# A change to a kernel

A Trainium2 kernel in raw Bass. Each change is traced through the code before it is run; then its result is given, and at the end why.

## The inputs

From the reference program:

~~~python
D_MODEL = 1024
BATCH = 1
SEQ = 256
DEPTH = 1
CHUNK = 64
D_MIX = 2 * D_MODEL
SSD_WIDTH = D_MIX // 2
SSD_HEAD_DIM = 64
SSD_HEADS = SSD_WIDTH // SSD_HEAD_DIM
SSD_GROUPS = 2
SSD_HPG = SSD_HEADS // SSD_GROUPS
SSD_STATE = 128
SSD_CONV = 4
SSD_CONV_CH = SSD_WIDTH + 2 * SSD_GROUPS * SSD_STATE
SC_WIDTH = D_MIX - SSD_WIDTH
SC_GROUP_DIM = 64
SC_GROUPS = SC_WIDTH // SC_GROUP_DIM
SC_CONV = 3
IN_COLS = SSD_WIDTH + SSD_CONV_CH + SSD_HEADS + 3 * SC_WIDTH
N_EXPERT_GROUPS = 4
EXPERTS_PER_GROUP = 8
N_EXPERTS = N_EXPERT_GROUPS * EXPERTS_PER_GROUP
TOP_K_IN_GROUP = 2
D_FF_EXPERT = D_MODEL // 2
EXPERT_BLOCK = 128
EPS = 1e-6
DEPTH_2 = 4
N_MIXERS = 3
N_FOX_LAYERS = (DEPTH_2 + 2) // 3
N_GLA_LAYERS = (DEPTH_2 + 1) // 3
N_GDN_LAYERS = DEPTH_2 // 3
RMS_EPS = 1e-6
FOX_HEADS = 8
FOX_HEAD_DIM = D_MODEL // FOX_HEADS
FOX_WIDTH = FOX_HEADS * FOX_HEAD_DIM
FOX_BLOCK = 128
FOX_FGATE_BIAS = 3.0
FOX_IN_DIM = 4 * FOX_WIDTH + FOX_HEADS
GLA_HEADS = 4
GLA_RANK = 16
def setup_inputs(seed=0):
    out = dict(first_inputs(seed))
    for name, value in second_inputs(seed + 1).items():
        if name != "x":
            out[name + "_2"] = value
    return out
def setup_inputs(seed=0):
    import zlib
    import numpy as np
    out = dict(_drawn_inputs(seed))
    spreads = {}
    factors = {'fox_q_gain_2': 8.0, 'fox_k_gain_2': 8.0, 'gla_o_gain_2': 4.555, 'gdn_o_gain_2': 5.685}
    for name, (base, spread) in spreads.items():
        noise = np.random.default_rng([zlib.crc32(name.encode()), seed]).standard_normal(out[name].shape)
        drawn = base * np.exp(spread * noise) if base else spread * noise
        out[name] = jnp.asarray(drawn.astype(out[name].dtype))
    for name, factor in factors.items():
        out[name] = (out[name] * factor).astype(out[name].dtype)
    return out
~~~

## The kernel

This version passes the check below. Parts that the changes do not touch are left out, as marked.

~~~python
from contextlib import ExitStack
import concourse.bass as bass
from concourse import mybir
F32 = mybir.dt.float32
F32R = mybir.dt.float32r
I32 = mybir.dt.int32
ALU = mybir.AluOpType
ACT = mybir.ActivationFunctionType
AX = mybir.AxisListType
P = 128
T = 256
NT = T // P
# ... lines 13 to 19 left out
UNITS = 4
UNIT = SLOT // UNITS
# ... lines 22 to 24 left out
FOX_H = 8
# ... lines 26 to 59 left out
UNIT_BASE, PAIR_BASE, _n, _m = {}, {}, 0, 0
for _l in LAYERS:
    UNIT_BASE[_l] = _n
    UNIT_BASE[_l + "_out"] = _n + UNITS * PROJ_BLOCKS[_l]
    _n += UNITS * (PROJ_BLOCKS[_l] + 2 * OUT_GROUPS[_l])
# ... lines 65 to 81 left out
ROW_USE = {"ssd": 1, "fox0": 2, "gdn": 3, "fox1": 4}
# ... lines 83 to 102 left out
def build(nc, x_in, norm_mix, w_in, ssd_conv_w, ssd_conv_b, dt_bias, a_log, d_skip, ssd_norm, sc_conv_w,
# ... lines 104 to 107 left out
    with ctx:
        def sb(name, shape, dt=F32):
            return ctx.enter_context(nc.sbuf_tensor(name, shape, dt))
        def sem(name):
            return ctx.enter_context(nc.semaphore(name))
        ring = sb("ring", [P, SLOTS, SLOT])
        x_res = sb("x_res", [P, NT, D])
        hn = sb("hn", [P, NT, D])
        hnT = sb("hnT", [P, KD, T])
# ... lines 117 to 121 left out
        spare = sb("spare", [P, 2 * KD * T + 2 * PARTS * UNIT])
        cm = sb("cm", [P, 44, T])
        vtm = sb("vtm", [P, NT, D])
        sq = sb("sq", [P, 2, 4, T])
        onehot = sb("onehot", [P, 32])
        colsel64 = sb("colsel64", [P, 8, 16])
        ident = sb("ident", [P, P])
        ones = sb("ones", [P, P])
        qgain = sb("qgain", [P, 1])
        upper = sb("upper", [P, P])
        supper = sb("supper", [P, P])
        slower = sb("slower", [P, P])
        upper64 = sb("upper64", [P, P])
        negmask = sb("negmask", [P, 2, P])
        iota_i = sb("iota_i", [P, CAP], I32)
        iota = sb("iota", [P, CAP])
        vec = sb("vec", [P, 2 * P])
        ss = sb("ss", [P, 12])
        w_dt = sb("w_dt", [P, KD, SSD_H])
        w_f = sb("w_f", [P, 2, KD, FOX_H])
        w_low = sb("w_low", [P, KD, 16])
        w_ab = sb("w_ab", [P, KD, 16])
        w_rt = sb("w_rt", [P, KD, NG + NE])
        w_gup = sb("w_gup", [16, BLK])
        g_ffn = sb("g_ffn", [P, KD // 2, 2])
        cols = sb("cols", [16, 8])
        ncols = sb("ncols", [16, 2])
        dsk = sb("dsk", [P, 8])
        heads = sb("heads", [P, 3, 2 * 16])
        rows = sb("rows", [16, 4, T])
        tok = sb("tok", [P, 8, 16])
        count_i = sb("count_i", [1, 1], I32)
        bank = [ctx.enter_context(nc.psum_tensor(f"bank{i}", [P, 512], F32)) for i in range(8)]
        cmf = cm[:].rearrange("p a b -> p (a b)")
        hnTf = hnT[:].rearrange("p a b -> p (a b)")
        def tiles(a, n, inner=T):
            return cmf[:, a * T:(a + n) * T].rearrange("p (n i) -> p n i", i=inner)
        def b2(i):
            return bank[i][:].rearrange("p (a b) -> p a b", b=T)
        def b4(i):
            return bank[i][:].rearrange("p (a b) -> p a b", b=P)
        s = {n: sem(n) for n in (
# ... lines 164 to 168 left out
            "hnT_high", "hnT_own", "hnT_split", "high_ready", "low_ready", "unit_done", "proj_copied", "small_done",
# ... lines 170 to 172 left out
            "row_arg", "qk_ready", "row_ln", "row_ready", "row_turned", "col_ready",
# ... lines 174 to 188 left out
        earlier = sb("earlier", [P, 8, 8])
        def column(r, R):
            return onehot[:, 15 - r:15 - r + R]
        def row_of(r, R, n=P):
            return ident[0:R, r:r + 1].to_broadcast([R, n])
# ... lines 194 to 217 left out
        f_banks = (0, 1, 4)
# ... lines 219 to 234 left out
        def released(n):
            for l in LAYERS:
                b = RING_BASE[l]
                if b <= n < b + PROJ_BLOCKS[l] + 2 * OUT_GROUPS[l]:
                    return s["low_ready"], UNIT_BASE[l] + UNITS * (n - b + 1)
            e = n - RING_BASE["moe"]
            return s["ring_used"], e + 1 + (EXTRA if e >= SLOTS else 0)
        def unit_of(u):
            for l in LAYERS:
                i, m = (u - UNIT_BASE[l]) // UNITS, (u - UNIT_BASE[l]) % UNITS
# ... lines 245 to 252 left out
        def bank_units(layer, b):
            if KINDS[layer][b // 2] == "channels":
                return UNIT_BASE[layer] + 2 * b + 2
            return UNIT_BASE[layer] + UNITS * (b // 2 + 1)
# ... lines 257 to 292 left out
        def _(sp):
            def by_chunks(w):
                return w.rearrange("(c p) n -> p c n", p=P)
            late = ((w_f[:, 0], by_chunks(fox_w_in[0][:, 4 * D:4 * D + FOX_H])),
                    (w_f[:, 1], by_chunks(fox_w_in[1][:, 4 * D:4 * D + FOX_H])),
# ... lines 298 to 303 left out
            def load_small(loads, done):
                for dst, src in loads:
                    sp.dma_start(dst, src, allow_slow_non_contiguous=True).then_inc(done, 16)
            for t in range(NT):
                sp.dma_start(x_res[:, t, :], x_in[0, t * P:(t + 1) * P, :]).then_inc(s["x_loaded"], 16)
            def put(n, halves):
                i = n % SLOTS
                if n >= SLOTS:
                    sp.wait_ge(*released(n - SLOTS))
                for dst, src in halves:
                    sp.dma_start(dst, src).then_inc(ready[i], 16)
# ... lines 315 to 317 left out
            for l in LAYERS:
# ... lines 319 to 323 left out
                for i in range(2 * groups):
                    g = groups - 1 - i // 2
                    put_block(RING_BASE[l + "_out"] + i, wo_of[l][g * D:(g + 1) * D, :], BLK * (i % 2))
                if l == "ssd":
                    n = RING_BASE["moe"]
                    for q in (0, 1):
                        for j in range(MOE_STEPS):
                            k = j - SLOTS
                            if q == 0 and 0 <= k < EXTRA:
                                if k == 0:
                                    sp.wait_ge(s["sq_summed"], 4)
                                if k == 2:
                                    sp.wait_ge(s["unit_done"], UNIT_BASE["ssd_out"] + 4 * UNITS)
                                if k == EXTRA - 1:
                                    sp.wait_ge(s["rt_done"], 1)
                                for dst, src in moe_loads(extra[k], q, j):
                                    sp.dma_start(dst, src).then_inc(extra_ready[k], 16)
                            else:
                                put(n, moe_loads(ring_halves(n % SLOTS), q, j))
                                n += 1
                    with sp.Fori(2, NQ) as q:
                        for j in range(MOE_STEPS):
                            i = (n + j) % SLOTS
                            sp.wait_ge(s["ring_used"], q * MOE_STEPS + (j - SLOTS + 1))
                            sp.sem_inc(s["sp_turn"], 1)
                            for dst, src in moe_loads(ring_halves(i), q, j):
                                sp.dma_start(dst, src).then_inc(ready[i], 16)
                    sp.wait_ge(s["rt_passes"], 1)
                    passes = sp.value_load(count_i[0:1, 0:1], min_val=1, max_val=T // CAP)
                    with sp.If(passes > 1):
                        sp.wait_ge(s["ring_used"], NQ * MOE_STEPS)
                        with sp.Fori(1, passes) as p:
                            with sp.Fori(0, NQ) as q:
                                for j in range(MOE_STEPS):
                                    for dst, src in moe_loads(ring_halves(0), q, j):
                                        sp.dma_start(dst, src).then_inc(ov_ready, 16)
                                    sp.wait_ge(ov_used, (p - 1) * (NQ * MOE_STEPS) + q * MOE_STEPS + (j + 1))
                                    sp.sem_inc(s["sp_turn"], 1)
            for k in range(4):
                n, t = k // 2, k % 2
                sp.wait_ge(s["x_ready"], X_BEFORE["end"] - 3 + k)
                c = slice(n * BLK, (n + 1) * BLK)
                sp.dma_start(out[0, t * P:(t + 1) * P, c], x_res[:, t, c]).then_inc(s["out_stored"], 16)
            sp.wait_ge(s["out_stored"], 16 * 4)
        @block.gpsimd
        def _(pool):
            n = [0]
            def link(ins):
                n[0] += 1
                ins.then_inc(s["pool_chain"], 1)
                pool.wait_ge(s["pool_chain"], n[0])
            link(nc.gpsimd.memset(ident[:], 0.0))
            link(nc.gpsimd.affine_select(out=ident[:], in_=ident[:], compare_op=ALU.not_equal, fill=1.0, base=0,
                                         pattern=[[-1, P]], channel_multiplier=1))
            pool.sem_inc(s["ident_ready"], 1)
            for t in (onehot, colsel64, negmask):
                link(nc.gpsimd.memset(t[:], 0.0))
            for t in (ones, upper, supper, slower, upper64, earlier):
                link(nc.gpsimd.memset(t[:], 1.0))
            link(nc.gpsimd.iota(iota_i[:], pattern=[[1, CAP]], base=0, channel_multiplier=0))
            link(nc.gpsimd.tensor_copy(iota[:], iota_i[:]))
            def select(a, op, fill, base, pattern, cmul):
                link(nc.gpsimd.affine_select(out=a, in_=a, compare_op=op, fill=fill, base=base,
                                             pattern=pattern, channel_multiplier=cmul))
            select(onehot[:], ALU.not_equal, 1.0, -15, [[1, 32]], 0)
            for half in (0, 1):
                select(colsel64[64 * half:64 * half + 64], ALU.not_equal, 1.0, half, [[2, 8], [-1, 16]], 0)
# ... lines 391 to 394 left out
            select(negmask[:, 1, :], ALU.is_ge, -1e30, 0, [[-1, P]], 1)
# ... lines 396 to 399 left out
        def _(act):
# ... lines 401 to 411 left out
            for tab, dst in zip((VEC_A, VEC_B), staged):
                at = 0
                for name, k in tab:
                    src = srcs[name]
                    flat = src.rearrange("a b c -> (a b c)") if len(src.shape) == 3 else src.rearrange("a b -> (a b)")
# ... lines 417 to 428 left out
            def high(end):
                for u in range(n_high[0], end):
                    n, w, width = unit_of(u)
                    act.wait_ge(ready[n % SLOTS], slot_value(n))
                    if u >= PARTS:
                        act.wait_ge(s["unit_done"], u - PARTS + 1)
                    af(part(w_h, u, width), w, ACT.Copy).then_inc(s["high_ready"], 1)
                n_high[0] = max(n_high[0], end)
            def layer_start(name):
# ... lines 438 to 444 left out
                else:
                    half_sum(name, 0)
                    if name != "moe":
                        high(UNIT_BASE[name] + 2)
                    half_sum(name, 1)
                if name not in ("ssd", "moe"):
                    high(UNIT_BASE[name] + 3)
            def out_high(name, pair, src, n=1):
                k = 2 * (pair % 4)
                if pair >= 4:
                    act.wait_ge(s["unit_done"], UNIT_BASE[name + "_out"] + UNITS + pair % 4 + 1)
                af(hnT_h[:, k:k + 2 * n, :], src, ACT.Copy).then_inc(s["out_high"], n)
# ... lines 457 to 466 left out
            def copy_bank(layer, b, dst, scale=1.0):
                g = PROJ_BASE[layer] + b
                done = bank_units(layer, b)
                high(min(done + PARTS, UNIT_BASE[layer + "_out"] + PARTS))
                act.wait_ge(s["unit_done"], done)
# ... lines 472 to 474 left out
            def squares(name, k, src):
# ... lines 476 to 479 left out
                af(sq[:, g % 2].rearrange("p a b -> p (a b)"), src, ACT.Square).then_inc(s["sq_ready"], 1)
# ... lines 481 to 485 left out
            def softplus_row(k, src, dst, parts):
                act.wait_ge(s["row_arg"], k)
                link(af(dst[0:parts], src[0:parts], ACT.Exp, scale=-1.0))
# ... lines 489 to 500 left out
            for dst, src in early:
                act.dma_start(dst, src, allow_slow_non_contiguous=True).then_inc(s["small_loaded"], 16)
# ... lines 503 to 512 left out
            for b in range(6):
                copy_bank("ssd", b, cmf[:, (8 + 2 * b) * T:(10 + 2 * b) * T])
                if b == 1:
                    softplus_row(1, rows[:, 1, :], rows[:, 2, :], 16)
# ... lines 517 to 531 left out
            for i in range(8):
                c, hq = i // 4, i % 4
# ... lines 534 to 541 left out
            for k in range(2):
                act.wait_ge(s["ssd_yready"], k + 1)
                act.wait_ge(s["z_ready"], 2)
                if k == 0:
                    high(UNIT_BASE["ssd_out"] + UNITS)
                squares("ssd", k, cmf[:, (8 + 4 * k) * T:(12 + 4 * k) * T])
            high(UNIT_BASE["ssd_out"] + 2 * UNITS + PARTS)
# ... lines 549 to 551 left out
            high(UNIT_BASE["ssd_out"] + 4 * UNITS)
# ... lines 553 to 583 left out
            def fox(occ, li, name):
# ... lines 585 to 587 left out
                softplus_row(SOFT_USE[name], rows[:, 1, :], rows[:, 2, :], 8)
# ... lines 589 to 599 left out
                def exponentials(h):
                    act.wait_ge(s["fox_l"], occ * FOX_H + h + 1)
# ... lines 602 to 606 left out
                for h in range(FOX_H):
                    k = occ * FOX_H + h
                    if h < FOX_H - 1:
# ... lines 610 to 615 left out
                act.wait_ge(s["fox_oc"], (occ + 1) * FOX_H)
                out_high(name, 3, tiles(22, 2))
                high(UNIT_BASE[name + "_out"] + 2 * UNITS)
            def gla():
# ... lines 620 to 627 left out
                for b in range(4):
                    copy_bank("gla", 4 + b, vtm[:, b % 2, (b // 2) * BLK:(b // 2 + 1) * BLK])
                    if b:
                        act.wait_ge(s["gla_dec"], 1)
                        dst, src, scale = ((20, 16, 1.0), (24, 16, -1.0), (28, 28, 1.0))[b - 1]
                        af(tf(dst, 4), tf(src, 4), ACT.Exp, scale=scale / 16).then_inc(s["gla_exp"], 1)
# ... lines 634 to 648 left out
                high(UNIT_BASE["gla_out"] + 2 * UNITS)
            def gdn():
                layer_start("gdn")
                norm_copies(NORMS.index("gdn"), VCOL["norm_w"] + 16)
                softplus_row(SOFT_USE["gdn"], rows[:, 1, :], rows[:, 2, :], 8)
                act.wait_ge(s["gdn_row_free"], 1)
                af(rows[0:8, 0], bank[5][0:8, T:2 * T], ACT.Exp, scale=-1.0).then_inc(s["gdn_beta_exp"], 1)
# ... lines 656 to 693 left out
                    out_high("gdn", b, tiles(16 + 2 * b, 2))
                high(UNIT_BASE["gdn_out"] + 2 * UNITS)
# ... lines 696 to 700 left out
        def _(dve):
# ... lines 702 to 744 left out
            def copied(layer, banks):
                done = bank_units(layer, banks - 1)
                low(min(done + PARTS, UNIT_BASE[layer + "_out"] + PARTS))
                dve.wait_ge(s["proj_copied"], PROJ_BASE[layer] + banks)
            def out_low(name, pair, src, n=1):
                k = 2 * (pair % 4)
                dve.wait_ge(s["out_high"], PAIR_BASE[name] + pair + n)
                v.tensor_tensor(hnT_l[:, k:k + 2 * n, :], src, hnT_h[:, k:k + 2 * n, :].bitcast(F32),
                                ALU.subtract).then_inc(s["out_low"], n)
            def moe_norm(col):
                u = NORMS.index("moe")
                for b, src in ((1, 7), (3, 0)):
                    dve.wait_ge(s["turned"], 4 * u + b + 1)
                    for j in (0, 1):
                        i = v.tensor_scalar(hnT[:, 2 * b + j, :], b2(src)[:, j, :],
# ... lines 760 to 765 left out
            def norm(name, col):
                u = NORMS.index(name)
                token_scale(name)
                for t in range(NT):
                    src = vtm if name == "fox0" else x_res
                    v.tensor_scalar(hn[:, t, :], src[:, t, :], ss[:, 4 + t:5 + t], None,
# ... lines 772 to 809 left out
            def add_projection(li):
                done = UNIT_BASE[LAYERS[li] + "_out"] + 2 * UNITS * (OUT_GROUPS[LAYERS[li]] - 1)
                following = ["moe", "gla", "gdn", "fox1", None][li]
                for k in range(4):
# ... lines 814 to 817 left out
                    low(min(done + UNITS * (n + 1) + PARTS, done + 2 * UNITS))
                    dve.wait_ge(s["unit_done"], done + UNITS * (n + 1))
# ... lines 820 to 828 left out
            def conv(src, dst, weights, stride, taps, bias=None, units=0):
                n = len(src)
                for d in range(taps):
                    tap = taps - 1 - d
                    for i in range(n):
                        w = vec[:, weights + stride * tap + i:weights + stride * tap + i + 1]
                        if d == 0 and bias is None:
                            x = v.tensor_scalar(dst[i], src[i], w, None, ALU.mult)
                        elif d == 0:
                            x = v.tensor_scalar(dst[i], src[i], w, vec[:, bias + i:bias + i + 1], ALU.mult, ALU.add)
                        else:
                            x = v.scalar_tensor_tensor(out=dst[i][:, d:T], in0=src[i][:, 0:T - d], scalar=w,
# ... lines 841 to 865 left out
            def softplus_args(k, R, src, bias, sign):
                link(v.tensor_scalar(rows[0:R, 0], src, bias, sign, ALU.add, ALU.mult))
                v.scalar_tensor_tensor(out=rows[0:R, 1], in0=rows[0:R, 0], scalar=-1.0, in1=rows[0:R, 0],
                                       op0=ALU.mult, op1=ALU.max).then_inc(s["row_arg"], 1)
                dve.wait_ge(s["row_ln"], k)
            def softplus_tail(R, dst):
                link(v.scalar_tensor_tensor(out=dst, in0=rows[0:R, 0], scalar=0.0, in1=rows[0:R, 2],
                                            op0=ALU.max, op1=ALU.add))
            low(UNITS + PARTS)
            dve.wait_ge(s["small_done"], 1)
            dve.wait_ge(s["consts_ready"], 1)
            softplus_args(1, 16, bank[5][0:16, 0:T], cols[0:16, 1:2], 1.0)
            softplus_tail(16, rows[0:16, 3])
            link(v.tensor_scalar(rows[0:16, 1], rows[0:16, 3], ncols[0:16, 0:1], None, ALU.mult))
            for c in range(NT):
                x = v.tensor_tensor_scan(rows[0:16, 2, c * P:(c + 1) * P], ones[0:16, :], rows[0:16, 1, c * P:(c + 1) * P],
                                         0.0, ALU.mult, ALU.add)
            x.then_inc(s["row_ready"], 1)
            for k in range(3):
                copied("ssd", 2 * k + 2)
                turned = bank_units("ssd", SSD_TANH_AFTER[k]) + PARTS
                conv_silu(k, 8 + 4 * k, VCOL["ssd_conv_w"] + 4 * k, 12, VCOL["ssd_conv_b"] + 4 * k,
                          (s["ssd_conv_done"], k + 1), turned, turned)
            dve.wait_ge(s["row_turned"], 1)
            v.tensor_copy(tok[:, 0:4, :], bank[5][:, T:T + 64].rearrange("p (a b) -> p a b", a=4)).then_inc(s["col_ready"], 1)
            dve.wait_ge(s["col_ready"], 1)
            for k in range(2):
# ... lines 893 to 904 left out
            low(UNIT_BASE["ssd_out"] + PARTS)
# ... lines 906 to 919 left out
            v.tensor_copy(tiles(30, 1, P)[:, :, :], b4(3)[:, 0:2, :])
            for j in range(4):
                x = v.tensor_tensor(tf(28, 2)[:, j * P:(j + 1) * P], b4(2)[:, j, :], upper[:], ALU.mult)
# ... lines 923 to 932 left out
            for i in range(8):
                c, hq = i // 4, i % 4
                g = hq // 2
# ... lines 936 to 939 left out
                for j in range(4):
                    h = 4 * hq + j
                    x = v.tensor_scalar(m[:, j * P:(j + 1) * P], b4(i % 2)[:, j, :], tok[:, c, h:h + 1], 0.0,
# ... lines 943 to 951 left out
            for k in range(2):
# ... lines 953 to 959 left out
                low(UNIT_BASE["ssd_out"] + (UNITS if k == 0 else 2 * UNITS + PARTS))
            def ssd_out(i, spread):
                return v.scalar_tensor_tensor(out=cm[:, 8 + i, :], in0=spread, scalar=vec[:, VCOL["ssd_norm"] + i:VCOL["ssd_norm"] + i + 1],
                                              in1=cm[:, 8 + i, :], op0=ALU.mult, op1=ALU.mult)
            rownorm("ssd", 2, 1.0 / BLK, ssd_out, ("ssd", 4, 8))
# ... lines 965 to 1018 left out
            def gathered(g):
                dve.wait_ge(s["moe_gath"], g + 1)
                for half in (0, 1):
                    gain = g_ffn[:].rearrange("p b r -> p (b r)")[:, 4 * half:4 * half + 4]
                    x = v.tensor_tensor(m_xg[:, 4 * half:4 * half + 4, :], b4(5 + half)[:],
# ... lines 1024 to 1075 left out
            token_scale("final")
            dve.wait_ge(s["gained"], NT)
            for t in range(NT):
                v.tensor_scalar(x_res[:, t, :], vtm[:, t, :], ss[:, 4 + t:5 + t], None, ALU.mult).then_inc(s["x_ready"], 1)
            dve.wait_ge(s["x_ready"], X_BEFORE["fox0"])
            def fox(occ, li, name):
                norm(name, VCOL["norm_w"] + 8 * (0 if occ == 0 else 3))
                low(UNIT_BASE[name] + PARTS)
                dve.wait_ge(s["small_done"], li + 1)
                softplus_args(SOFT_USE[name], FOX_H, bank[5][0:FOX_H, 0:T], cols[0:FOX_H, 2 + occ:3 + occ], -1.0)
                softplus_tail(FOX_H, rows[0:FOX_H, 1])
                link(v.tensor_tensor_scan(rows[0:FOX_H, 3], ones[0:FOX_H, 0:1].to_broadcast([FOX_H, T]), rows[0:FOX_H, 1], 0.0, ALU.mult, ALU.subtract))
                v.tensor_scalar(rows[0:FOX_H, 2], rows[0:FOX_H, 3], -1.0, None, ALU.mult).then_inc(s["row_ready"], 1)
                low(UNIT_BASE[name] + 2 * UNITS + PARTS)
                dve.wait_ge(s["row_turned"], ROW_USE[name])
                link(v.tensor_copy(tok[:, 5:7, 0:FOX_H], bank[5][:, T:T + 16].rearrange("p (a b) -> p a b", a=2)))
                def qk_out(i, spread):
                    gain = VCOL["fox_q_gain"] + occ if i < 8 else VCOL["fox_k_gain"] + occ
                    if i < 8:
                        return v.scalar_tensor_tensor(out=cm[:, i, :], in0=spread, scalar=qgain[:, 0:1], in1=cm[:, i, :],
                                                      op0=ALU.mult, op1=ALU.mult)
                    return v.scalar_tensor_tensor(out=cm[:, i, :], in0=spread, scalar=vec[:, gain:gain + 1], in1=cm[:, i, :],
                                                  op0=ALU.mult, op1=ALU.mult)
                qcol = VCOL["fox_q_gain"] + occ
                link(v.tensor_scalar(qgain[:, 0:1], vec[:, qcol:qcol + 1], float(P) ** -0.5, None, ALU.mult))
                low(UNIT_BASE[name] + 7 * UNITS + PARTS)
                rownorm(name, 16, 1.0 / P, qk_out)
                dve.sem_inc(s["qk_ready"], 1)
                low(UNIT_BASE[name + "_out"] + PARTS)
                silu_z(li, 16)
                def logits(h):
                    dve.wait_ge(s["fox_s"], occ * FOX_H + h + 1)
                    src = bank[f_banks[h % 3]]
                    v.scalar_tensor_tensor(out=f_l[h % 2][:, 0:P], in0=src[:, 0:P], scalar=tok[:, 5, h:h + 1],
                                           in1=negmask[:, 1, :], op0=ALU.add, op1=ALU.add)
                    link(v.scalar_tensor_tensor(out=f_l[h % 2][:, P:3 * P], in0=src[:, P:3 * P],
                                                scalar=tok[:, 6, h:h + 1], in1=negmask[:].rearrange("p a b -> p (a b)"),
# ... lines 1113 to 1118 left out
                for h in range(FOX_H + 1):
                    k = occ * FOX_H + h
                    if h < FOX_H:
# ... lines 1122 to 1130 left out
                    if h < FOX_H - 2:
# ... lines 1132 to 1136 left out
            def ones_free(R, n):
                return ones[0:R, 0:1].to_broadcast([R, n])
            def gla():
                norm("gla", VCOL["norm_w"] + 8)
                low(UNIT_BASE["gla"] + PARTS)
                dve.wait_ge(s["small_done"], 3)
                v.tensor_copy(rows[0:16, 0], bank[5][0:16, 0:T]).then_inc(s["gla_low"], 1)
                low(UNIT_BASE["gla"] + UNITS + PARTS)
# ... lines 1145 to 1155 left out
                for k in range(GLA_H * T // GLA_CH):
                    if k % 4 == 3:
                        low(min(n_low[0] + 1, bank_units("gla", 4) + PARTS))
                    x = v.tensor_tensor_scan(tf(16, 4)[:, k * 64:(k + 1) * 64], ones[:, 0:64], tf(20, 4)[:, k * 64:(k + 1) * 64],
# ... lines 1160 to 1171 left out
                low(UNIT_BASE["gla_out"] + PARTS)
# ... lines 1173 to 1175 left out
                for k in (0, 1):
                    x = v.tensor_tensor(tiles(24 + 2 * k, 2, P), b4(k), upper64[:].unsqueeze(1).to_broadcast([P, 4, P]),
# ... lines 1178 to 1201 left out
                                                  in1=cm[:, 8 + i, :], op0=ALU.mult, op1=ALU.mult)
                rownorm("gla", GLA_H, 1.0 / GLA_DV, out, ("gla", 0, 8))
                add_projection(2)
            def gdn():
                norm("gdn", VCOL["norm_w"] + 16)
                low(UNIT_BASE["gdn"] + PARTS)
                dve.wait_ge(s["small_done"], 4)
                softplus_args(SOFT_USE["gdn"], 8, bank[5][0:8, 0:T], cols[0:8, 5:6], 1.0)
                softplus_tail(8, rows[0:8, 3])
                v.tensor_scalar(rows[0:8, 1], rows[0:8, 3], ncols[0:8, 1:2], None, ALU.mult).then_inc(s["gdn_row_free"], 1)
                dve.wait_ge(s["gdn_row_free"], 1)
                for c in range(NT):
                    x = v.tensor_tensor_scan(rows[0:8, 2, c * P:(c + 1) * P], ones[0:8, :], rows[0:8, 1, c * P:(c + 1) * P],
                                             0.0, ALU.mult, ALU.add)
                dve.wait_ge(s["gdn_beta_exp"], 1)
                link(v.tensor_scalar(rows[0:8, 0], rows[0:8, 0], 1.0, None, ALU.add))
                v.reciprocal(rows[0:8, 0], rows[0:8, 0]).then_inc(s["row_ready"], 1)
                def gdn_conv(k):
                    copied("gdn", 2 * k + 2)
                    turned = bank_units("gdn", GDN_TANH_AFTER[k]) + PARTS
                    conv_silu(3 + k, 4 * k, VCOL["gdn_conv_w"] + 4 * k, 16, None, (s["gdn_conv_done"], k + 1), turned, turned)
                gdn_conv(0)
                dve.wait_ge(s["row_turned"], ROW_USE["gdn"])
                v.tensor_copy(tok[:, 0:4, 0:8], bank[5][:, T:T + 32].rearrange("p (a b) -> p a b", a=4)).then_inc(s["col_ready"], 1)
                dve.wait_ge(s["col_ready"], 2)
# ... lines 1227 to 1230 left out
                low(UNIT_BASE["gdn_out"] + PARTS)
# ... lines 1232 to 1240 left out
                for k in range(4):
                    c, hf = k // 2, k % 2
                    dve.wait_ge(s["gdn_xt"], k + 1)
                    v.tensor_tensor(vtm[:, c, hf * BLK:(hf + 1) * BLK].rearrange("p (h d) -> p h d", h=4), b4(k % 2),
# ... lines 1245 to 1250 left out
                for dst, b, col in ((g_kdec, 2, 4), (g_kbg, 3, 5)):
                    x = v.tensor_tensor(dst.rearrange("p (h r d) -> p h r d", h=4, r=2), b4(b).unsqueeze(2).to_broadcast([P, 4, 2, P]),
# ... lines 1253 to 1256 left out
                for c in range(NT):
                    for hf in (0, 1):
# ... lines 1259 to 1262 left out
                        for j in range(4):
                            col = tok[:, c, 4 * hf + j:4 * hf + j + 1]
                            v.tensor_scalar(g_dt[hf][:, j * P:(j + 1) * P], b4(b[0])[:, j, :], col, 0.0, ALU.subtract, ALU.min)
                            x = v.tensor_scalar(g_d[hf][:, j * P:(j + 1) * P], b4(b[0])[:, j, :], col, 0.0,
                                                ALU.subtract, ALU.max)
                        x.then_inc(s["gdn_arg"], 1)
                        v.tensor_tensor(g_km[hf], b4(b[1])[:, 0:2, :], slower[:].unsqueeze(1).to_broadcast([P, 2, P]), ALU.mult)
                        link(v.tensor_tensor(g_qm[hf], b4(b[1])[:, 2:4, :], upper[:].unsqueeze(1).to_broadcast([P, 2, P]), ALU.mult))
# ... lines 1271 to 1280 left out
                    for hf in (0, 1):
                        dve.wait_ge(s["gdn_q_ready"], 12 * c + hf + 1)
                        v.tensor_tensor(g_R[hf].rearrange("p (h d) -> p h d", h=4), g_Q[hf].rearrange("p (h d) -> p h d", h=4),
                                        ident[:].unsqueeze(1).to_broadcast([P, 4, P]), ALU.add).then_inc(s["gdn_r_ready"], 1)
# ... lines 1285 to 1326 left out
        def _(pe):
            mm, tr = nc.tensor.matmul, nc.tensor.transpose
            def norm(name):
                u = NORMS.index(name)
                for t in range(NT):
                    pe.wait_ge(s["xn_ready"], NT * u + t + 1)
                    for k in range(4):
                        x = tr(b2(6 + k // 2)[:, k % 2, t * P:(t + 1) * P], hn[:, t, k * P:(k + 1) * P], ident[:])
                        if t == NT - 1 and k % 2:
                            x.then_inc(s["turned"], 1)
                for b in (2, 3):
                    pe.wait_ge(s["hnT_act"] if b == 2 else s["hnT_dve"], 2 * u + 1)
                    for j in (0, 1):
                        for t in range(NT):
                            k = 2 * b + j
                            x = tr(b2(6 + b % 2)[:, j, t * P:(t + 1) * P], hn[:, t, k * P:(k + 1) * P], ident[:])
# ... lines 1343 to 1359 left out
            def project(name, first, end):
                for i in range(first, end):
                    kind = KINDS[name][i]
                    for m in range(UNITS):
                        u, g = UNIT_BASE[name] + UNITS * i + m, PROJ_BASE[name] + 2 * i
# ... lines 1365 to 1381 left out
                        x.then_inc(s["unit_done"], 1)
# ... lines 1383 to 1395 left out
            def spread(name, R, pick):
                r, _, n = ROWN[name]
                pe.wait_ge(s["rownorm_ready"], r + 1)
                for b in range(n // 2 // SHARE.get(name, 1)):
# ... lines 1400 to 1402 left out
                    for j in (0, 1):
                        picked = pick(2 * b + j)
                        m = P // len(picked)
                        for i, head in enumerate(picked):
                            for t in range(NT):
                                a = t * R + head
                                x = mm(b2(6 + g % 2)[m * i:m * i + m, j, t * P:(t + 1) * P],
                                       heads[:, 1, a:a + 1].to_broadcast([P, m]), ident[:], start=True, stop=True)
                    x.then_inc(s["spread_done"], 1)
            def out_projection(name, groups=None):
                for g in (range(OUT_GROUPS[name]) if groups is None else groups):
                    for n in (0, 1):
                        if name == "ssd" and g == 0 and n == 1:
                            pe.wait_ge(s["ssd_yready"], 1)
                        for m in range(UNITS):
                            u = UNIT_BASE[name + "_out"] + UNITS * (2 * g + n) + m
# ... lines 1419 to 1428 left out
                            x.then_inc(s["unit_done"], 1)
            pe.wait_ge(s["ident_ready"], 1)
            pe.wait_ge(s["vec_loaded"], 16 * (len(VEC_A) + len(VEC_B)))
            tr(bank[5][:, 0:NA], cm[0:NA, 0, 0:P], ident[0:NA, 0:NA]).then_inc(s["vec_turned"], 1)
            tr(bank[5][:, P:P + NB], cm[0:NB, 1, 0:P], ident[0:NB, 0:NB]).then_inc(s["vec_turned"], 1)
            norm("ssd")
            normed("ssd")
            pe.wait_ge(s["consts_ready"], 1)
            split_ready("ssd")
            project("ssd", 0, 1)
            pe.wait_ge(s["small_loaded"], 16 * N_EARLY)
            pe.wait_ge(s["vec_ready"], 1)
            small(bank[5][0:16, 0:T], w_dt)
            project("ssd", 1, 3)
            pe.wait_ge(s["row_ready"], 1)
            for k in range(4):
                c = k % 2
                x = tr(bank[5][:, T + 16 * k:T + 16 * k + 16], rows[0:16, 2 + k // 2, c * P:(c + 1) * P], ident[0:16, 0:16])
            x.then_inc(s["row_turned"], 1)
            project("ssd", 3, 11)
            pe.wait_ge(s["ssd_conv_done"], 3)
            pe.wait_ge(s["proj_copied"], 22)
            for k in range(4):
                c, hf = k // 2, k % 2
                if k >= 2:
                    pe.wait_ge(s["ssd_xt_used"], k - 1)
                for j in range(4):
                    x = tr(b4(k % 2)[:, j, :], cm[:, 8 + 4 * hf + j, c * P:(c + 1) * P], ident[:])
                x.then_inc(s["ssd_xt_done"], 1)
                if k == 1:
                    sum_squares("sc", 16, lambda i: colsel64[:, i, :])
            pe.wait_ge(s["col_ready"], 1)
            for g in range(2):
                tr(b4(3)[:, g, :], cm[:, 16 + g, 0:P], ident[:])
            mm(bank[3][:, 2 * P:2 * P + 16], row_of(P - 1, P), tok[:, 0, :], start=True, stop=True)
            for j in range(4):
                c, g = j // 2, j % 2
                x = mm(b4(2)[:, j, :], cm[:, 16 + g, c * P:(c + 1) * P], cm[:, 18 + g, c * P:(c + 1) * P], start=True, stop=True)
            x.then_inc(s["ssd_g_done"], 1)
            spread("sc", 16, lambda i: [2 * i, 2 * i + 1])
            pe.wait_ge(s["ssd_xdte"], 1)
            pe.wait_ge(s["spread_used"], 4)
            for g in range(2):
                x = mm(bank[6 + g][:], tiles(30, 1, P)[:, g, :], hn[:, 0, g * BLK:(g + 1) * BLK], start=True, stop=True)
            x.then_inc(s["ssd_state"], 1)
            def ssd_spread(i):
                c, hq = i // 4, i % 4
                if i >= 2:
                    pe.wait_ge(s["ssd_exp"], i - 1)
                for j in range(4):
                    x = mm(b4(i % 2)[:, j, :], row_of(4 * hq + j, 16), rows[0:16, 2, c * P:(c + 1) * P], start=True, stop=True)
                x.then_inc(s["ssd_bc"], 1)
            pe.wait_ge(s["ssd_xt_used"], 4)
            ssd_spread(0)
            for i in range(8):
                c, hq = i // 4, i % 4
                if i < 7:
                    ssd_spread(i + 1)
                pe.wait_ge(s["ssd_m"], i + 1)
                if c == 1:
                    pe.wait_ge(s["ssd_state_used"], 1)
                for j in range(4):
                    h = 4 * hq + j
                    dst = b2(2 + hq)[64 * (h % 2):64 * (h % 2) + 64, j // 2, c * P:(c + 1) * P]
# ... lines 1493 to 1504 left out
            for t in range(NT):
                pe.wait_ge(s["x_ready"], X_BEFORE["moe"] - 1 + t)
                for k in range(KD):
                    b = [6, 7, 4, 0][k // 2]
                    x = tr(b2(b)[:, k % 2, t * P:(t + 1) * P], x_res[:, t, k * P:(k + 1) * P], ident[:])
# ... lines 1510 to 1520 left out
            mm(bank[5][:, P + NE:P + 2 * NE], ones[:], r_mask[:, 0, :], start=True, stop=False)
            mm(bank[5][:, P + NE:P + 2 * NE], supper[:], r_mask[:, 1, :], start=False, stop=True)
            for t in range(NT):
                x = mm(bank[5][:, T:T + NE], ones[:], r_mask[:, t, :], start=(t == 0), stop=(t == 1))
            x.then_inc(s["rt_rank"], 1)
            def gather(g, acc):
                pe.wait_ge(s["moe_sel"], g + 1)
                pe.wait_ge(s["moe_acc"], acc)
                for k in range(KD):
                    for t in range(NT):
                        own = slice(2 * P * (k // 2) + k % 2, 2 * P * (k // 2 + 1), 2)
                        x = mm(b4(5 + k // 4)[:, k % 4, :], hn[:, t, own], m_S[:, t, :],
                               start=(t == 0), stop=(t == NT - 1))
                x.then_inc(s["moe_gath"], 1)
            def pe_quad(q, it, g, wait_slot, release):
# ... lines 1536 to 1547 left out
                for t in range(NT):
                    x = tr(bank[7][:, t * P:(t + 1) * P], m_SG[:, t, :], ident[:])
# ... lines 1550 to 1552 left out
                for c in range(STEPS_DOWN):
                    x = tr(b4(2)[:, c, :], m_h[:, c * P:(c + 1) * P], ident[:])
# ... lines 1555 to 1597 left out
            def turn_rows(use, name, pairs):
                pe.wait_ge(s["row_ready"], use)
                for k, (src, R) in enumerate(pairs):
                    x = tr(bank[5][:, T + R * k:T + R * k + R], src, ident[0:R, 0:R])
                x.then_inc(s["row_turned"], 1)
            def fox(occ, li, name):
                norm(name)
                normed(name)
                small(bank[5][0:FOX_H, 0:T], w_f[:, occ])
                split_ready(name)
                project(name, 0, 2)
                turn_rows(ROW_USE[name], name, [(rows[0:FOX_H, 3, t * P:(t + 1) * P], FOX_H) for t in range(NT)])
# ... lines 1610 to 1613 left out
                spread(name, 16, lambda i: [i])
                project(name, 7, 8)
                pe.wait_ge(s["proj_copied"], PROJ_BASE[name] + 16)
                pe.wait_ge(s["qk_ready"], occ + 1)
                def scores(h):
                    k = occ * FOX_H + h
                    if h >= 3:
                        pe.wait_ge(s["fox_l"], k - 2)
                    q, kk = cm[:, h, :], cm[:, 8 + h, :]
                    for t, (a, b) in enumerate(((0, P), (P, 3 * P))):
                        mm(bank[f_banks[h % 3]][:, a:b], q[:, t * P:(t + 1) * P], kk[:, 0:b - a], start=True, stop=False)
                        x = mm(bank[f_banks[h % 3]][:, a:b], row_of(h, FOX_H), rows[0:FOX_H, 2, 0:b - a], start=False, stop=True)
                    x.then_inc(s["fox_s"], 1)
                for h in range(3):
                    scores(h)
                for h in range(FOX_H):
                    k = occ * FOX_H + h
                    pe.wait_ge(s["fox_p"], k + 1)
                    if h >= 2:
                        pe.wait_ge(s["fox_tc"], k - 1)
                    for j in range(3):
                        x = tr(bank[2 + h % 2][:, j * P:(j + 1) * P], f_p[h % 2][:, j * P:(j + 1) * P], ident[:])
                    x.then_inc(s["fox_t"], 1)
                    if h < FOX_H - 3:
# ... lines 1638 to 1647 left out
            def gla():
# ... lines 1649 to 1654 left out
                for h in range(GLA_H):
                    x = mm(b2(4 + h // 2)[:, h % 2, :], w_gup[:, h * P:(h + 1) * P], rows[0:16, 0], start=True, stop=True)
# ... lines 1657 to 1660 left out
                for h in range(GLA_H):
                    for t in range(NT):
                        i, tt = 2 * h + t, slice(t * P, (t + 1) * P)
                        x = mm(b4(i // 4)[:, i % 4, :], cm[:, 4 + h, tt], cm[:, h, tt], start=True, stop=True)
                x.then_inc(s["gla_at"], 1)
                for t in range(NT):
                    for h in range(GLA_H):
                        x = tr(b4(2 + t)[:, h, :], cm[:, 28 + h, t * P:(t + 1) * P], ident[:])
# ... lines 1669 to 1693 left out
                        update(2)
                x.then_inc(s["gla_o"], 1)
                sum_squares("gla", GLA_H, lambda i: column(i // 2, GLA_H))
                spread("gla", GLA_H, lambda i: [i])
                out_projection("gla")
            def gdn():
                norm("gdn")
                normed("gdn")
                small(bank[5][0:8, 0:T], w_ab[:, :, 0:8], last=False)
                small(bank[5][0:8, T:2 * T], w_ab[:, :, 8:16])
                split_ready("gdn")
                project("gdn", 0, 2)
                turn_rows(ROW_USE["gdn"], "gdn", [(rows[0:8, r, t * P:(t + 1) * P], 8) for r in (2, 0) for t in range(NT)])
                project("gdn", 2, 3)
                pe.wait_ge(s["col_ready"], 2)
                mm(bank[5][:, T + 32:T + 40], row_of(P - 1, P), tok[:, 0, 0:8], start=True, stop=True).then_inc(s["gdn_last"], 1)
                project("gdn", 3, 4)
                project("gdn", 4, 5)
                sum_squares("gdn_qk", 8, lambda i: column(i, 8), [0])
                project("gdn", 5, 6)
                sum_squares("gdn_qk", 8, lambda i: column(i, 8), [1])
                spread("gdn_qk", 8, lambda i: [i])
                pe.wait_ge(s["gdn_conv_done"], 4)
                pe.wait_ge(s["proj_copied"], PROJ_BASE["gdn"] + 12)
                for k in range(4):
# ... lines 1719 to 1721 left out
                    for j in range(4):
                        x = tr(b4(k % 2)[:, j, :], cm[:, 8 + 4 * hf + j, c * P:(c + 1) * P], ident[:])
                    x.then_inc(s["gdn_xt"], 1)
                pe.wait_ge(s["gdn_qk_ready"], 1)
                for c in range(NT):
                    for h in range(GDN_QH):
                        x = tr(b4(2 + c)[:, h, :], cm[:, 4 + h, c * P:(c + 1) * P], ident[:])
                x.then_inc(s["gdn_kt"], 1)
                pe.wait_ge(s["gdn_xtc"], 4)
                def blocks(a):
                    return a.rearrange("p (h d) -> p h d", d=P)
                def decays(c, hf):
                    b, cc = g_banks[hf], slice(c * P, (c + 1) * P)
                    for j in range(4):
                        mm(b4(b[0])[:, j, :], row_of(4 * hf + j, 8), rows[0:8, 2, cc], start=True, stop=True)
                    for j in range(2):
                        k = cm[:, 4 + 2 * hf + j, cc]
                        mm(b4(b[1])[:, j, :], k, k, start=True, stop=True)
                        x = mm(b4(b[1])[:, 2 + j, :], k, cm[:, 2 * hf + j, cc], start=True, stop=True)
                    x.then_inc(s["gdn_bc"], 1)
                decays(0, 0)
                for c in range(NT):
                    decays(c, 1)
                    if c == 0:
                        pe.wait_ge(s["gdn_ktc"], 1)
                    for hf in (0, 1):
# ... lines 1748 to 1750 left out
                        for j in range(4):
                            x = tr(b4(g_banks[hf][3])[:, j, :], blocks(g_QT[hf])[:, j, :], ident[:])
                        x.then_inc(s["gdn_turned"], 1)
                    for j in range(6):
                        for hf in (0, 1):
# ... lines 1756 to 1759 left out
                            for h in range(4):
                                if j < 5:
                                    mm(b4(g_banks[hf][3])[:, h, :], QT[:, h, :], Q[:, h, :], start=True, stop=True)
                                x = mm(b4(g_banks[hf][4])[:, h, :], Q[:, h, :], QT[:, h, :], start=True, stop=True)
                            x.then_inc(s["gdn_power"], 1)
                        for hf in (0, 1):
                            QT, R = blocks(g_QT[hf]), blocks(g_R[hf])
                            pe.wait_ge(s["gdn_qt_ready"], 12 * c + 2 * j + hf + 1)
                            pe.wait_ge(s["gdn_r_ready"], 14 * c + 2 * j + hf + 1)
                            for h in range(4):
                                x = mm(b4(g_banks[hf][2])[:, h, :], QT[:, h, :], R[:, h, :], start=True, stop=True)
# ... lines 1771 to 1773 left out
                    for hf in (0, 1):
                        pe.wait_ge(s["gdn_r_ready"], 14 * c + 13 + hf)
                        R = blocks(g_R[hf])
                        for h in range(4):
                            if c == 1:
                                mm(b4(g_banks[hf][4])[:, h, :], blocks(g_kbg)[:, 4 * hf + h, :], R[:, h, :], start=True, stop=True)
                            x = mm(b4(g_banks[hf][3])[:, h, :], R[:, h, :], vtm[:, c, (4 * hf + h) * P:(4 * hf + h + 1) * P],
# ... lines 1781 to 1787 left out
                for h in range(8):
                    x = mm(b4(h // 4)[:, h % 4, :], blocks(g_kdec)[:, h, :], u[h // 4][:, h % 4, :], start=True, stop=True)
# ... lines 1790 to 1793 left out
                for h in range(8):
                    x = mm(b4(2 + h // 4)[:, h % 4, :], blocks(g_w[h // 4])[:, h % 4, :], state[:, h, :], start=True, stop=True)
# ... lines 1796 to 1830 left out
~~~

## The check

Each version is built for the chip and then run in the instruction-level simulator with its race detector on. The run must end, and the outputs must be finite and agree with the reference within bounds. A version can fail by a data race, a semaphore race, a deadlock, NaN or inf, wrong values, a read of memory that it has not written, or a refusal by the build. The simulator fills memory that was never written with NaN and refuses most reads of bytes that still belong to an earlier tile.

## Change 1, to the kernel above

~~~diff
--- before.py
+++ after.py
@@ -333,7 +333,7 @@
                                 if k == 0:
                                     sp.wait_ge(s["sq_summed"], 4)
                                 if k == 2:
-                                    sp.wait_ge(s["unit_done"], UNIT_BASE["ssd_out"] + 4 * UNITS)
+                                    pass
                                 if k == EXTRA - 1:
                                     sp.wait_ge(s["rt_done"], 1)
                                 for dst, src in moe_loads(extra[k], q, j):
~~~

### Trace

1. The diff has one hunk, in the SP stream, branch `l == "ssd"`, `q == 0`. Before the loads of `extra[2]`, `sp.wait_ge(s["unit_done"], UNIT_BASE["ssd_out"] + 4 * UNITS)` becomes `pass`. No buffer, shape, count or increment changes. The destinations are `extra[2]` and any later extra that relied on the same wait; the semaphore is `unit_done`.

2. What did the removed value mean? PE increments `unit_done` with `x.then_inc(s["unit_done"], 1)` on the last instruction of each unit. In `out_projection` the index is `u = UNIT_BASE[name + "_out"] + UNITS * (2 * g + n) + m`. With `UNITS = 4`, and two SSD groups as the `4 * UNITS` bounds imply, `(g, n)` gives blocks 0 to 3. Units therefore run from base+0 to base+15. The wait for base+16 meant that every matmul of the SSD output projection had completed.

3. What do those matmuls read? The operands are the high and low splits: `hnT_h`, written by `out_high`; `hnT_l`, written by `out_low`; and the weight parts written by `af(part(w_h, u, width), w, ACT.Copy)` and its low counterpart. The size of `spare`, `2 * KD * T + 2 * PARTS * UNIT`, is exactly two activation splits plus two sets of `PARTS` weight parts. That makes `spare` their home. The definition of `extra` is left out, so the overlap of `extra[2]` with `spare` is inferred from sizes and from the removed wait, not read off a line.

4. Which waits remain on SP before `k == 2`? For `j` from 0 to `SLOTS-1` the branch is `put(n, ...)`, whose `released(n - SLOTS)` returns `s["low_ready"], UNIT_BASE[l] + UNITS * (n - b + 1)` for a layer block. If the MoE blocks follow the SSD ones in the ring, the last such put concerns the last SSD output block. Its value is base + 4*4 = base+16 on `low_ready`.

5. Does `low_ready` at base+16 imply that PE has finished? It says that DVE has made the low part of unit base+15. That part is an input of PE's unit base+15, so the increment comes before the matmuls of that unit. The recycling wait on the producing side is `act.wait_ge(s["unit_done"], u - PARTS + 1)`. For u = base+15 it guarantees only `unit_done >= base + 16 - PARTS`, leaving the last `PARTS` units possibly unfinished. These units still read their weight parts and the activation split, so this wait does not replace the removed one.

6. Could the wait at `k == 0` close it? `sp.wait_ge(s["sq_summed"], 4)` concerns the squares sums, which precede normalisation. ACT places `squares("ssd", k, ...)` before `high(UNIT_BASE["ssd_out"] + 4 * UNITS)`, so the sums do not depend on the last output units. The step from `k = 0` through `k = 2` issues only DMAs between those waits: extras take the `if` branch and no `put` lies between them. Issuing the DMAs for `extra[0]` and `extra[1]` does not wait for PE.

7. Could `rt_done` close it? `if k == EXTRA - 1` waits on `rt_done`, after routing. Routing needs `x_ready` of the updated residual, and DVE's `add_projection` waits on `unit_done`, so `rt_done` would imply the removed value. That covers `k == 2` only if `EXTRA` is 3. The value of `EXTRA` is in a part left out. Two separate tests, one literal and one symbolic, suggest more than three extras, with `k == 2` starting one region and the last extra another. If so, `rt_done` comes after the `extra[2]` DMA has been issued and protects only the last.

8. Does hardware order help? The DMA runs on the SDMA engines and PE reads through its own SBUF ports; the Trainium skill's architecture overview says engines run in parallel and synchronise only through semaphores. SP could thus overwrite split operands while the last SSD output matmuls stream them. `extra_ready[k]` orders later readers of the extra but not earlier readers of the old bytes.

9. Is there a hang or counting risk? The change removes only a wait; no increment goes missing, and `extra_ready[k]` receives the same number of increments. SP merely arrives earlier, so deadlock does not follow.

10. Weighing: the wait removed is the only printed one tying the `extra[2]` DMA to the end of the SSD output matmuls. `low_ready` falls short by up to `PARTS` units. The remaining doubt is the unseen placement of `extra` and the value of `EXTRA`. Wrong values could follow on some schedules, but the unordered write against PE's reads is expected to be reported first. The forecast is a data race.

Verdict before the run: it fails with a data race (chance of passing: 10 in 100).

### Result

The version failed with a data race.

~~~text
RaceCondition: Single-core race (core 0)
WRITE(spare) without proper synchronization with prior op READ(hnT_h) which is PE instruction #1417, but this WRITE is only synchronized with PE instructions through #1415. The current op is SDMA packets on HWDGE queue of SP (qSPDynamicHW) engines 0,1,2,3,4,5,6,7,8,9,10,11,12,13,14,15 (#55 on engine 0).
Prior Instruction I-5713 :  PE Matmult out=[dt.float32@bank2_set:[[512, 128], [1, 512]]] in=[dt.float32r@w_l_set:[[3072, 128], [1, 512]], dt.float32r@hnT_h_set+512:[[2048, 128], [1, 128]]] start_tensor_calc=False stop_tensor_calc=False tile_size=(128, 128) tile_position=(0, 0) 
Current Instruction I-123 :  SP DMACopy out=[dt.float32@spare_set:[[10240, 128], [1024, 2], [1, 1024]]] in=[dt.float32@in_w_gate_set+393216:[[1024, 128], [524288, 2], [1, 1024]]] queue=qSPDynamicHW mode=Copy oob_is_err=True cce_op=AluOpType.bypass single_packet=False ant_dge_precooked=True  update:S[extra_ready2]+=16
~~~

## Why change 1 failed

Another version passed the same check. Against the failing version (the hunks that bear on the fault; 10 others are left out):

~~~diff
--- before.py
+++ after.py
@@ -333,7 +334,7 @@
                                 if k == 0:
                                     sp.wait_ge(s["sq_summed"], 4)
                                 if k == 2:
-                                    pass
+                                    sp.wait_ge(s["unit_done"], UNIT_BASE["ssd_out"] + 4 * UNITS)
                                 if k == EXTRA - 1:
                                     sp.wait_ge(s["rt_done"], 1)
                                 for dst, src in moe_loads(extra[k], q, j):
~~~

The message names a write to `spare` by an SP DMA with `update:S[extra_ready2]+=16`, so it is the `extra[2]` load, which follows the `k == 2` test that became `pass`. The earlier access is a PE matmul reading `w_l` and `hnT_h`. The write covers 2 × 1024 = 2048 elements per partition from the start of `spare`. The `hnT_h` row is also 2048, so `hnT_h` likely lies there. The pair fits the SSD output projection, though the message does not name the layer.

With the wait gone, SP issues the load without knowing that the output units are finished. The message says it is ordered with PE only through #1415, and the reader is #1417. A likely source of that partial order is `low_ready` from an earlier `put`: a weight part's low half is made before its own matmuls, and ACT's recycling wait `u - PARTS + 1` lags by `PARTS` units.

The restored `sp.wait_ge(s["unit_done"], UNIT_BASE["ssd_out"] + 4 * UNITS)` cures it, because it needs all 16 output units complete. That line also protected the original kernel.

The deciding rule, from the architecture page, is that engines synchronise only through semaphores. DMA and PE use separate SBUF ports, so a chip could overwrite operands still being read; not run.

The trace in hindsight. Steps 2 to 5 decided it: the removed value means 16 finished units, and `low_ready` can hold with the last `PARTS` units unfinished. Step 3's sizes agree with the message: 2 × 2048 + 2 × 3072 = 10240, the printed row of `spare`.

Step 3's placement of `extra[2]` was an inference and step 7's reading of `EXTRA` a guess. Step 4's ring order and step 6's reading of `sq_summed` rested on left-out lines. The result settles that `extra[2]` lies in `spare`, over `hnT_h`, and that no remaining wait ordered it. It does not print `EXTRA` or say which wait gave the order through #1415.

To carry over. When a wait before a DMA into reused SBUF is removed, find the last reader of the old bytes and check that a remaining wait implies that reader's completion, not merely that its inputs were prepared.
